# A change to a kernel

A Trainium2 kernel in raw Bass. Each change is traced through the code before it is run; then its result is given, and at the end why.

## The inputs

From the reference program:

~~~python
D_MODEL = 1024
BATCH = 1
SEQ = 512
DEPTH = 2
CHUNK = 64
HEAD_DIM = 64
GROUP_WIDTH = D_MODEL // 4
N_HEADS = GROUP_WIDTH // HEAD_DIM
ROPE_THETA = 10000.0
NEG_INF = -1e30
A_PREV_CHUNKS = 8
REL_CLIP = 128
MLA_NOPE_DIM = HEAD_DIM
MLA_ROPE_DIM = HEAD_DIM // 2
MLA_V_DIM = HEAD_DIM
MLA_Q_RANK = 192
MLA_KV_RANK = 128
Q_BLOCK = 128
SWA_WINDOW = 128
SWA_PREV_CHUNKS = SWA_WINDOW // CHUNK
SWA_KV_HEADS = 2
MEM_LEN = 256
MEM_HEADS = 4
SPLIT_WIDTHS = (
    GROUP_WIDTH, GROUP_WIDTH, GROUP_WIDTH, GROUP_WIDTH,
    MLA_Q_RANK, MLA_KV_RANK, MLA_ROPE_DIM, GROUP_WIDTH,
    GROUP_WIDTH, SWA_KV_HEADS * HEAD_DIM, SWA_KV_HEADS * HEAD_DIM, GROUP_WIDTH,
    GROUP_WIDTH, GROUP_WIDTH,
)
PROJ_WIDTH = sum(SPLIT_WIDTHS)
MIX_WIDTH = D_MODEL
FOURIER_WIDTH = MIX_WIDTH // 2
N_HEADS_2 = (MIX_WIDTH - FOURIER_WIDTH) // HEAD_DIM
N_KV_HEADS = 2
KV_GROUP = N_HEADS_2 // N_KV_HEADS
WINDOW = 128
BLOCK = 128
D_FF = 2816
CONV_WIDTH = 3
EPS = 1e-6
def setup_inputs(seed=0):
    out = dict(first_inputs(seed))
    for name, value in second_inputs(seed + 1).items():
        if name != "x":
            out[name + "_2"] = value
    return out
def setup_inputs(seed=0):
    import zlib
    import numpy as np
    out = dict(_drawn_inputs(seed))
    spreads = {}
    factors = {'rel_bias': 5.623,
     'mla_q_norm': 8.0,
     'w_uq': 2.736,
     'mla_kv_norm': 8.0,
     'swa_sinks': 8.0,
     'norm1_2': 3.302,
     'b_fourier_2': 3.193,
     'q_norm_2': 7.105,
     'k_norm_2': 7.786,
     'sink_2': 8.0,
     'g_fourier_out_2': 6.106,
     'g_attn_out_2': 5.27,
     'norm2_2': 5.481,
     'conv_b_2': 5.363}
    for name, (base, spread) in spreads.items():
        noise = np.random.default_rng([zlib.crc32(name.encode()), seed]).standard_normal(out[name].shape)
        drawn = base * np.exp(spread * noise) if base else spread * noise
        out[name] = __import__('jax').numpy.asarray(drawn.astype(out[name].dtype))
    for name, factor in factors.items():
        out[name] = (out[name] * factor).astype(out[name].dtype)
    return out
~~~

## The kernel

This version passes the check below. Parts that the changes do not touch are left out, as marked.

~~~python
from contextlib import ExitStack
import numpy as np
import concourse.bass as bass
from concourse import mybir
ALU = mybir.AluOpType
ACT = mybir.ActivationFunctionType
AX = mybir.AxisListType
F32 = mybir.dt.float32
F32R = mybir.dt.float32r
I32 = mybir.dt.int32
P = 128
DEPTH = 2
TOK = 512
DM = 1024
KD = DM // P
TT = TOK // P
HD = 64
# ... lines 18 to 30 left out
RING = 4
# ... lines 32 to 37 left out
def b1_chunk(l, k):
    return 2 * k if l == 0 and k < 2 else l * B1_CHUNKS + 2 + k
def b2_chunk(l, k):
    return B2_FIRST + l * B2_CHUNKS + k
def segments():
# ... lines 43 to 46 left out
    for l in range(DEPTH):
        if l:
# ... lines 49 to 52 left out
            segs.append((b2_chunk(l, 8), 4, SLOT, "mixed", row + 8, True, PIECES))
        c = b2_chunk(l, 12)
# ... lines 55 to 62 left out
W_IN_TILES = ["aq0", "aq1", "ak0", "ak1", "av0", "av1", "ag0", "ag1", "mq0", "mq1", "mg0", "mg1",
              "bkv", "bq0", "bq1", "ck", "cq0", "cq1", "cv", None, None, None, "cg0", "cg1", "bg0", "bg1"]
# ... lines 65 to 67 left out
def fourier_units(l):
    units = []
    for n in range(2, 2 * TT):
        units += [[], [("u", l, n % TT, n // TT)]]
    units += [[], [("A", l, 1, 0)]] + [[("A", l, cs, i)] for cs, i in ((0, 0), (1, 1), (0, 1))]
    units += [[("pq", l, n)] for n in range(5)]
    for o in range(4):
        units += [[("yP", l, o)], [("yQ", l, o)]]
    return units
def b1_units(l):
    units = []
    for t in ("bkv", "bq0", "bq1", "ck"):
        units += [[], [], [], [("w", l, t)]]
    units += [[("lat_ms", l)]] + [[], [], [], [("w", l, "cq0")]]
    units += [[("lat_q", l), ("lat_kv", l)]] + [[], [], [], [("w", l, "cq1")]] + [[], [], [], [("w", l, "cv")]]
# ... lines 83 to 88 stand in the diff
        units += [[]] * 7 + [[("w", l, t)]]
    return units
def units_in_step(block, t):
    return 3 if block == 1 and t < 4 else 2
def ring_plan():
    plan, uses, at, places = {}, [0] * 8, [0], [0]
    def take(*names, banks=range(RING)):
        for name in names:
            b = banks[at[0] % len(banks)]
            take_on(b, name)
            at[0] += 1
# ... lines 100 to 105 left out
    def interleave(pairs, units, block):
        n, left = 0, list(units)
        for t in range(len(pairs) + 2):
            if t < len(pairs):
                for it in pairs[t]:
                    plan[("S", it["n"])] = (None, pair_bank(it), uses[pair_bank(it)])
            if t >= 2 and (t - 2) % TT == TT - 1:
                take_on(n % 2, ("bc", pairs[t - 2][0]["o"]))
                n += 1
            if 1 <= t <= len(pairs):
                for it in pairs[t - 1]:
# ... lines 117 to 122 left out
    for l in range(DEPTH):
        for s in range(2):
            take(*[("w", l, t) for t in W_IN_TILES[2 * s:2 * s + 2]])
            if l == 0:
                take(*[(("mk", "mv")[s], l, t) for t in range(2)])
        take(*[("w", l, t) for t in W_IN_TILES[4:AHEAD]], ("tv", l, "av0"), ("tv", l, "av1"))
        interleave(pairs_block1(l), b1_units(l), 1)
        take(*[("wout", l, t) for t in range(KD)])
        ahead = l + 1 < DEPTH
        take(*[("mk", l + 1, 0)] * ahead, ("mean", l), ("mean_bc", l), *[("mk", l + 1, 1), ("mv", l + 1, 0)] * ahead, ("var", l), ("ln_bc", l),
             *[("mv", l + 1, 1)] * ahead)
# ... lines 134 to 143 stand in the diff
        take(*[("wo", l, t) for t in range(KD)])
        for h, (f0, nf) in enumerate(HALVES):
            for f in range(f0, f0 + nf):
                take(("gate", l, f))
                if f == 1:
                    take_on(5, ("inv_bc", 2 * l + 1))
                take(("val", l, f))
                if f == 0:
                    take_on(4, ("ms", 2 * l + 1))
            take(*[("down", l, h, t) for t in range(KD)])
# ... lines 154 to 190 left out
def build(nc, dram, out):
# ... lines 192 to 194 left out
    with ctx:
# ... lines 196 to 210 left out
        probs = place("probs", [P, 3, TOK], F32)
        probs_t = place("probs_t", [P, 2, TOK], F32)
        tmp = place("tmp", [P, 4, TOK], F32)
        pos_i = place("pos_i", [P, TOK], I32, at[0] - 4 * TOK * 4)
        ident = place("ident", [P, P], F32)
# ... lines 216 to 230 left out
        rtok = place("rtok", [P, 8], F32)
# ... lines 232 to 241 left out
        qb, kb, vb = place1("qb", [P, 4, TOK]), place1("kb", [P, 4, TOK]), place1("vb", [P, TT, 256])
        qc, kc, vc = place1("qc", [P, 2, TOK]), place1("kc", [P, TOK]), place1("vc", [P, TT, P])
        qm = place1("qm", [P, 2, TOK])
        raw = place1("raw", [P, 3, TOK])
# ... lines 246 to 261 left out
        q2, k2, v2 = place1("q2", [P, 4, TOK]), place1("k2", [P, TOK]), place1("v2", [P, TT, P])
# ... lines 263 to 274 left out
        banks = [ctx.enter_context(nc.psum_tensor(f"ring{i}", [P, 512], F32)) for i in range(RING)]
        s_bank = [ctx.enter_context(nc.psum_tensor(f"scores{i}", [P, 512], F32)) for i in range(2)]
        o_bank = [ctx.enter_context(nc.psum_tensor(f"outs{i}", [P, 512], F32)) for i in range(2)]
        banks += s_bank + o_bank
        sems = {}
        def S(name):
            if name not in sems:
                sems[name] = ctx.enter_context(nc.semaphore(name))
            return sems[name]
        class Chain:
            def __init__(self, eng, name):
                self.eng, self.sem, self.n, self.i, self.per = eng, S(name), 0, None, 0
            def step(self, ins):
                self.n += 1
                ins.then_inc(self.sem, 1)
                self.eng.wait_ge(self.sem, self.n if self.i is None else self.i * self.per + self.n)
# ... lines 291 to 298 left out
        def wait_full(eng, name, i=None, per=0):
            v = ring[name][0] + 1
            eng.wait_ge(S("ring_full"), v if i is None else i * per + v)
        def freed(name):
            return S(f"ring_freed{ring[name][1]}")
        def wait_taken(eng, name, i=None, per=0):
            v = ring[name][2] + 1
            eng.wait_ge(freed(name), v if i is None else i * per + v)
# ... lines 307 to 310 left out
        def q_of(it):
            b, t, lo = it["branch"], it["pair"], 64 * it["par"]
            cols = slice(it["qt"] * P, it["qt"] * P + P)
            if b == "B":
                return qb[0:96, it["h"], cols]
            return {"A": qa, "C": qc, "M": qm, "W": q2}[b][lo:lo + 64, t, cols]
        def k_of(it, l):
# ... lines 318 to 324 left out
            return {"C": kc, "W": k2}[b][lo:lo + 64, cols]
        def v_of(it, l, j):
            b, h, kt = it["branch"], it["h"], it["k0"] + j
            if b == "M":
                return vm[:, kt, h * 64:h * 64 + 64]
            if b in "AB":
# ... lines 331 to 337 stand in the diff
                    for k in range(2):
# ... lines 339 to 345 stand in the diff
                            c = c0 + k + s
                            body(c % 2, lambda a, c=c: i * 2 + (c + a), i * 2 + (row + k + s),
                                 lambda a, c=c: i + (c // 2 + a), width, kind, True, by_act, pieces)
                for r in range(k + 2 * pairs, n):
                    c = c0 + r
# ... lines 351 to 356 stand in the diff
                sp.dma_start(w_stage[:, slot, 0:width], dram[kind][row]).then_inc(S(f"w_landed{slot}"), 16)
                if not reuse and slot == 0:
# ... lines 359 to 364 stand in the diff
                for dst, key in ((ident, "ident"), (ones, "ones")):
                    sp.dma_start(dst[:, :], dram[key]).then_inc(S("const_loaded"), 16)
# ... lines 367 to 373 stand in the diff
            def split(slot, chunk, row, use, width, kind, reuse, by_act, pieces):
                if not by_act:
                    pool.wait_ge(S(f"w_landed{slot}"), use(0) * 16 + 16)
                    if reuse:
                        pool.wait_ge(S("w_used"), chunk(-1))
                    for n in range(pieces):
                        cols = slice(n * width // pieces, (n + 1) * width // pieces)
                        ins = nc.gpsimd.tensor_tensor(w_hi[:, slot, cols], w_stage[:, slot, cols],
                                                      one_row[:, 0:1].to_broadcast([P, width // pieces]), ALU.mult)
                    ins.then_inc(S("w_hi_done"), 1)
                if not reuse and slot == 0:
                    return
                source = w_stage[:, slot, :]
                if by_act == "fold":
                    source, width = w_fold, 2 * FOLD_COLS
                    pool.wait_ge(S(f"w_landed{slot}"), use(0) * 16 + 16)
                    for n in range(pieces):
# ... lines 391 to 393 left out
                        ins = nc.gpsimd.tensor_tensor(w_fold[:, mirrored if 2 * n >= pieces else cols], w_stage[:, slot, cols],
                                                      w_stage[:, slot, mirrored], ALU.subtract if 2 * n >= pieces else ALU.add)
                    ins.then_inc(S("w_folded"), 1)
                pool.wait_ge(S("w_hi_done"), chunk(1))
                if not reuse:
                    pool.wait_ge(S("w_split"), 1)
                for n in range(pieces):
                    cols = slice(n * width // pieces, (n + 1) * width // pieces)
                    ins = nc.gpsimd.tensor_tensor(w_lo[:, slot, cols], source[:, cols], w_hi[:, slot, cols].bitcast(F32), ALU.subtract)
                ins.then_inc(S("w_split"), 1)
            stream_loop(pool, split)
        @block.tensor
        def _(pe):
# ... lines 407 to 410 left out
            def mm(o, lhs, rhs, start, stop, last=False):
                ins = nc.tensor.matmul(o, lhs, rhs, start=start, stop=stop, skip_group_check=True)
                if last:
                    ins.then_inc(S("ring_full"), 1)
                elif used[0]:
                    ins.then_inc(S("w_used"), 1)
                    used[0] = False
                return ins
            def r3(o, lh, ll, rh, rl, start, stop, last=False):
                mm(o, ll, rh, start, False)
                mm(o, lh, rl, False, False)
                mm(o, lh, rh, False, stop, last)
            def acquire(name, i=None, per=0):
                v = ring[name][2]
                if v > 0:
                    pe.wait_ge(freed(name), v if i is None else i * per + v)
# ... lines 427 to 439 stand in the diff
                       k == 0, k == KD - 1, k == KD - 1)
            def attention(pairs, l, block, between):
                N = len(pairs)
                for t in range(N + 2):
                    if t < N:
                        it = pairs[t][0]
                        if t == 0 or it["branch"] != pairs[t - 1][0]["branch"]:
                            operands_ready(it, l)
                        for it in pairs[t]:
                            nc.tensor.matmul(acquire(("S", it["n"]))[:, 0:it["nb"] * P], q_of(it), k_of(it, l),
                                             start=True, stop=True, skip_group_check=True).then_inc(S("scores_ready"), 1)
                    if t >= 2:
                        pair = pairs[t - 2]
# ... lines 453 to 459 left out
                        for j in range(it["nb"]):
                            for it in pair:
                                lo = 64 * it["par"]
                                ins = nc.tensor.matmul(o_bank[it["o"] % 2][lo:lo + 64, it["qt"] * P:it["qt"] * P + P], v_of(it, l, j),
                                                       probs_t[:, it["par"], j * P:j * P + P], start=(j == 0), stop=(j == it["nb"] - 1),
                                                       skip_group_check=True)
                                if j == it["nb"] - 1:
                                    ins.then_inc(S("pv_done"), 1)
                    if 1 <= t <= N:
                        for it in pairs[t - 1]:
                            pe.wait_ge(S("exp_done"), it["n"] + 1)
                            o = acquire(("T", it["n"]))
                            for j in range(it["nb"]):
                                ins = nc.tensor.transpose(o[:, j * P:j * P + P], probs[:, it["n"] % 3, j * P:j * P + P], ident[:, :])
                            ins.then_inc(S("ring_full"), 1)
# ... lines 475 to 478 left out
            def spread_heads(o):
                pe.wait_ge(S("inv_ready"), o + 1)
                b = acquire(("bc", o))
                for qt in range(TT):
                    for par in range(2):
                        c = 4 * par + qt
                        ins = nc.tensor.matmul(b[64 * par:64 * par + 64, qt * P:qt * P + P], row_inv[:, o % 2, c:c + 1].to_broadcast([P, HD]),
                                               ident[:, :], start=True, stop=True, skip_group_check=True)
                ins.then_inc(S("ring_full"), 1)
            def operands_ready(it, l):
                if it["branch"] == "W":
                    wait_taken(pe, ("k_bc", l))
                    wait_taken(pe, ("tv2", l))
# ... lines 492 to 497 left out
                if it["branch"] == "C":
                    wait_taken(pe, ("tv", l, "cv"))
                    pe.wait_ge(S("rope_done"), 11 * l + 7)
                if it["branch"] == "B":
                    for name in [("uk", l, h) for h in range(4)] + [("uv", l, t) for t in range(TT)] + [("uq", l, h) for h in range(4)]:
                        wait_taken(pe, name)
                    pe.wait_ge(S("rope_done"), 11 * l + 11)
            def mean(name, col, tiles, ready, first=True, last=True):
                o = acquire(name) if first else bank(name)
                for k, x in enumerate(tiles):
                    ready(k)
                    rows = x.shape[0]
                    for t in range(TT):
                        ins = nc.tensor.matmul(o[:, col + t:col + t + 1], x[:, t * P:t * P + P], ones[0:rows, 0:1],
                                               start=(first and k == 0 and t == 0), stop=(k == len(tiles) - 1), skip_group_check=True)
                if last:
                    ins.then_inc(S("ring_full"), 1)
            def spread(name, r, col):
                o = acquire(name)
                for t in range(TT):
                    ins = nc.tensor.transpose(o[:, t * P:t * P + P], r[:, col + t:col + t + 1].to_broadcast([P, P]), ident[:, :])
                ins.then_inc(S("ring_full"), 1)
            def after(name, first):
                return lambda k: pe.wait_ge(S(name), first + k + 1)
            def transpose_all(name, source, x):
                wait_taken(pe, source)
                o = acquire(name)
                for j in range(TT):
                    ins = nc.tensor.transpose(o[:, j * P:j * P + P], x[:, j * P:j * P + P], ident[:, :])
                ins.then_inc(S("ring_full"), 1)
            def later_projections(l, c0):
# ... lines 529 to 549 left out
                yield from tile("cq0", 4, c, lambda k: slice(k * 256, k * 256 + P))
                pe.wait_ge(S("lat_inv"), l + 1)
                spread(("lat_q", l), rtok, 0)
                spread(("lat_kv", l), rtok, 4)
                yield
                yield from tile("cq1", 4, c, lambda k: slice(k * 256 + P, k * 256 + 2 * P))
# ... lines 556 to 561 left out
                for h in range(4):
                    o = acquire(("uk", l, h))
# ... lines 564 to 567 left out
                transpose_all(("tv", l, "cv"), ("w", l, "cv"), qb[:, 2, :])
                yield
                for t in range(TT):
                    o = acquire(("uv", l, t))
# ... lines 572 to 574 left out
                    if t % 2 == 1:
                        yield
                for h in range(4):
                    o = acquire(("uq", l, h))
                    w = slice(h * 96, h * 96 + 96)
                    w1 = slice(384 + h * 96, 384 + h * 96 + 96)
                    r3(o[0:96, :], w_hi[:, c % 2, w], w_lo[:, c % 2, w], lat_h[:, 0, :], lat_l[:, 0, :], True, False)
# ... lines 582 to 587 stand in the diff
                o = acquire(("u", l, t, ch))
                for k in range(KD):
                    if halves and k == KD // 2:
                        yield
                    r3(o[:, 0:256], xh[:, k, t * P:t * P + P], xl[:, k, t * P:t * P + P],
                       w_hi[:, c % 2, k * 256:k * 256 + 256], w_lo[:, c % 2, k * 256:k * 256 + 256],
                       k == 0, k == KD - 1, k == KD - 1)
            def fourier(l, c0):
                for n in range(2, 2 * TT):
                    if n == TT:
                        begin_chunk(c0 + 4)
                    yield from u_tile(l, c0 + 3 + n // TT, n % TT, n // TT, halves=True)
# ... lines 600 to 604 left out
                def sequence_transform(cs, i, last=True):
                    pe.wait_ge(S("u_split"), 2 * TT * l + TT * (i + 1))
                    o = acquire(("A", l, cs, i))
# ... lines 608 to 673 left out
            for l in range(DEPTH):
# ... lines 675 to 684 left out
                with pe.Fori(0, AHEAD // 4 - 1) as i:
                    for s in range(2, 4):
                        begin_chunk(i * 2 + (c0 + s))
                        for t in range(2):
                            proj(("w", l, W_IN_TILES[2 * s + t]), (c0 + s) % 2, t, i, 1)
                pe.wait_ge(S("const_loaded"), 16 * 4)
                for t in range(2):
                    transpose_all(("tv", l, f"av{t}"), ("w", l, f"av{t}"), qb[:, t, :])
                attention(PAIRS[l], l, 1, later_projections(l, c0))
                c = c0 + 13
                with pe.Fori(0, 2) as i:
                    for s in range(2):
                        begin_chunk(i * 2 + (c + s))
                        for t in range(2):
                            o = acquire(("wout", l, 2 * s + t), i, 1)
# ... lines 700 to 709 left out
                spread(("mean_bc", l), stat, 0)
                if ahead:
                    memory(l + 1, 0, 1)
                    memory(l + 1, 1, 0)
                mean(("var", l), 0, [g[:, k, :] for k in range(0, KD, 2)], after("centred_sum", KD // 2 * l))
                pe.wait_ge(S("ln_inv"), l + 1)
                spread(("ln_bc", l), rtok, 0)
                if ahead:
# ... lines 718 to 742 stand in the diff
                for t in (0, 1, 2, 3, 4):
# ... lines 744 to 749 stand in the diff
                    o = acquire(("hmt", l))
                    for j in range(TT):
                        ins = nc.tensor.transpose(o[:, j * P:j * P + P], probs[:, 0, j * P:j * P + P], ident[:, :])
                    ins.then_inc(S("ring_full"), 1)
                begin_chunk(c0 + 3)
                for _ in u_tile(l, c0 + 3, 0, 0):
                    pass
# ... lines 757 to 760 left out
                o = acquire(("k_bc", l))
                for j in range(TT):
                    for h in range(2):
                        ins = nc.tensor.matmul(o[h * HD:h * HD + HD, j * P:j * P + P], head_inv[:, 4, j, h:h + 1].to_broadcast([P, HD]),
                                               ident[:, :], start=True, stop=True, skip_group_check=True)
                ins.then_inc(S("ring_full"), 1)
# ... lines 767 to 770 left out
                spread(("yf_bc", l), rtok, 0)
                spread(("ya_bc", l), rtok, 4)
# ... lines 773 to 785 left out
                for h, (f0, nf) in enumerate(HALVES):
                    first = 0
                    if h == 0:
# ... lines 789 to 794 left out
                        proj(("gate", l, 1), (c + 1) % 2, 0)
                        pe.wait_ge(S("norm_inv"), 2 * l + 2)
                        spread(("inv_bc", 2 * l + 1), rtok, 0)
                        proj(("val", l, 1), (c + 1) % 2, 1)
                    with pe.Fori(0, (nf - first) // 2) as i:
                        for s in range(2):
                            f = f0 + first + s
                            begin_chunk(i * 2 + (c + first + s))
                            proj(("gate", l, f), (c + first + s) % 2, 0, i, 1)
                            proj(("val", l, f), (c + first + s) % 2, 1, i, 1)
                    c += nf
                    pe.wait_ge(S("act_split"), FT * l + f0 + nf - 2)
                    with pe.Fori(0, 2) as i:
                        for s in range(4):
                            begin_chunk(i * 4 + (c + s))
                            o = acquire(("down", l, h, s), i, 1)
# ... lines 811 to 815 left out
                                   k == 0, k == nf - 1, k == nf - 1)
                    c += KD
        @block.scalar
        def _(act):
            A = nc.scalar.activation
            chain = Chain(act, "act_chain")
            def load(dst, src, name):
# ... lines 823 to 832 stand in the diff
                first, last = (0, width) if half is None else (half * width // 2, (half + 1) * width // 2)
                source = w_stage[:, c % 2, :] if folded is None else w_fold
                if half != 1:
                    if folded is None:
                        act.wait_ge(S(f"w_landed{c % 2}"), c // 2 * 16 + 16)
                    else:
# ... lines 839 to 841 left out
                ins = A(w_hi[:, c % 2, first:last], source[:, first:last], ACT.Copy)
                if half != 0:
                    ins.then_inc(S("w_hi_done"), 1)
# ... lines 845 to 858 left out
            def take_memory(l, half, t):
                name = (("mk", "mv")[half], l, t)
                wait_full(act, name)
                A((km, vm)[half][:, t, :], bank(name)[:, 0:MEM], ACT.Copy).then_inc(freed(name), 1)
# ... lines 863 to 896 left out
            def evac(name, dst, func=ACT.Copy, rows=slice(0, P), cols=slice(0, TOK), **kw):
                wait_full(act, name)
                A(dst, bank(name)[rows, cols], func, **kw).then_inc(freed(name), 1)
            for l in range(DEPTH):
                def w(t):
                    return ("w", l, t)
# ... lines 903 to 929 left out
                for t in range(2):
                    evac(w(f"mg{t}"), g[:, 6 + t, :], ACT.Silu)
                def token_major(name, dst):
                    wait_full(act, name)
                    A(dst, bank(name)[:, :].rearrange("p (j c) -> p j c", j=TT), ACT.Copy).then_inc(freed(name), 1)
                for t in range(2):
                    token_major(("tv", l, f"av{t}"), va[:, :, t * P:t * P + P])
                def later_projections():
                    slot = [0]
                    def until(n):
                        while slot[0] < n:
                            slot[0] += 1
                            yield
                    def round_halves(n, c):
                        for half in range(2):
                            yield from until(n + half)
                            round_chunk(c, half=half)
                    for n, k, name, rows, sq_rows in ((3, 2, "bkv", P, P), (7, 0, "bq0", P, P), (11, 1, "bq1", 96, 64)):
                        if name != "bq0":
                            yield from round_halves(n - 3, b1_chunk(l, 7 if name == "bkv" else 8))
                        yield from until(n)
                        wait_full(act, w(name))
                        chain.step(A(raw[0:rows, k, :], bank(w(name))[0:rows, :], ACT.Copy))
                        A(tmp[0:sq_rows, k, :], bank(w(name))[0:sq_rows, :], ACT.Square).then_inc(freed(w(name)), 1)
                    yield from until(15)
                    evac(w("ck"), kc[:, :])
                    yield from until(16)
                    round_chunk(b1_chunk(l, 9), half=0)
                    wait_full(act, ("lat_ms", l))
                    chain.step(A(stat[:, 0:4], bank(("lat_ms", l))[:, 0:4], ACT.Sqrt, bias=V("eps6"), scale=1024.0 / 192))
# ... lines 960 to 973 stand in the diff
                        act.wait_ge(S("lat_normed"), 3 * l + k + 1)
                        A(lat_h[0:rows, j, :], raw[0:rows, j, :], ACT.Copy).then_inc(S("lat_hi"), 1)
                    yield from until(25)
# ... lines 977 to 984 stand in the diff
                    evac(w("cv"), qb[:, 2, :])
                    for n in range(2):
                        yield from until(30 + n)
                        round_chunk(b1_chunk(l, 11), half=n)
                        for h in (2 * n, 2 * n + 1):
                            evac(("uk", l, h), kb[0:64, h, :], rows=slice(0, 64))
                    yield from until(32)
                    token_major(("tv", l, "cv"), vc[:, :, :])
                    for n in range(2):
                        yield from until(33 + n)
                        for t in (2 * n, 2 * n + 1):
                            evac(("uv", l, t), vb[:, t, :], cols=slice(0, 256))
                    for n in range(2):
# ... lines 998 to 1021 stand in the diff
                if ahead:
                    load(mem_f[:, :, :], dram["mem"], "mem_loaded")
                    load_bias(l + 1)
                round_chunk(b1_chunk(l, 14))
                round_chunk(b1_chunk(l, 15))
                if ahead:
                    split_memory(l + 1)
                round_chunk(b1_chunk(l, 16))
                if ahead:
                    for half in range(2):
                        round_chunk(mem_chunk(l + 1, half))
                    take_memory(l + 1, 0, 0)
                else:
                    act.wait_ge(S("rope_done"), 11 * DEPTH)
                    load(cos64[:, :], dram["cos_w"], "tables_loaded")
                    load(sin64[:, :], dram["sin_w"], "tables_loaded")
                    load(head_ones[:, :], dram["head_ones"], "tables_loaded")
# ... lines 1039 to 1041 left out
                if ahead:
                    take_memory(l + 1, 0, 1)
                    round_chunk(b1_chunk(l + 1, 0))
                    take_memory(l + 1, 1, 0)
                evac(("var", l), stat[:, 4:8], ACT.Sqrt, cols=slice(0, 4), bias=V("eps5"))
# ... lines 1047 to 1053 left out
                if ahead:
                    take_memory(l + 1, 1, 1)
                    round_chunk(b1_chunk(l + 1, 1))
# ... lines 1057 to 1059 left out
            for l in range(DEPTH):
                def norm_std(name, n=4, scale=1.0):
                    wait_full(act, name)
                    A(stat[:, 0:n], bank(name)[:, 0:n], ACT.Sqrt, bias=V("eps6"), scale=scale).then_inc(freed(name), 1)
                norm_std(("ms", 2 * l))
                for t in range(5):
                    name = ("q", l, t) if t < 4 else ("k", l)
                    wait_full(act, name)
# ... lines 1068 to 1082 stand in the diff
                def u_side(n):
                    name = ("u", l, n % TT, n // TT)
                    wait_full(act, name)
                    A(eo[:, n % 2, 0, :], bank(name)[:, P:2 * P], ACT.Copy, scale=rtok[:, n % TT:n % TT + 1]).then_inc(S("u_side"), 1)
                def parts(tile, n):
                    return tile[:, n % TT, :].rearrange("p (s c) -> p s c", s=2)[:, :, n // TT * P:n // TT * P + P]
                def u_hi(n):
# ... lines 1090 to 1093 left out
                round_chunk(b2_chunk(l, 4))
                def fourier():
                    for n in range(2, 2 * TT):
                        if n == 2:
                            u_hi(0)
                        if n in (4, 5):
                            round_chunk(b2_chunk(l, 5), half=n - 4)
# ... lines 1101 to 1106 left out
                    round_chunk(b2_chunk(l, 6))
# ... lines 1108 to 1113 left out
                    for n in range(5):
                        name, rows = ("pq", l, n), slice(0, P if n < 4 else 1)
                        wait_full(act, name)
                        A(pq_h[rows, n, :], bank(name)[rows, 0:SEQF], ACT.Copy).then_inc(S("pq_hi"), 1)
# ... lines 1118 to 1209 left out
        def _(dve):
# ... lines 1211 to 1261 left out
            def rope(swapped, x, rows, cosine, sine, outs, sem):
                v.tensor_tensor(swapped, swapped, sine[rows, :], ALU.mult).then_inc(S("sine_part"), 1)
# ... lines 1264 to 1266 left out
                for dst in outs:
                    v.tensor_tensor(dst, x, swapped, ALU.add).then_inc(S(sem), 1)
# ... lines 1269 to 1335 left out
            def x_lo(k, gain=None):
                dve.wait_ge(S("x_hi"), KD * x_stage[0] + k + 1)
                if gain is None:
                    ins = v.tensor_tensor(xl[:, k, :], xt[:, k, :], xh[:, k, :].bitcast(F32), ALU.subtract)
                else:
                    ins = v.scalar_tensor_tensor(out=xl[:, k, :], in0=xt[:, k, :], scalar=V(gain, k), in1=xh[:, k, :].bitcast(F32),
                                                 op0=ALU.mult, op1=ALU.subtract)
                ins.then_inc(S("x_split"), 1)
                if k == KD - 1:
                    x_stage[0] += 1
            for l in range(DEPTH):
# ... lines 1347 to 1351 left out
                def later_projections():
                    slot = [0]
                    def until(n):
                        while slot[0] < n:
                            slot[0] += 1
                            yield
                    yield from until(16)
                    wait_taken(dve, ("lat_ms", l))
                    v.reciprocal(rtok[:, :], stat[:, :]).then_inc(S("lat_inv"), 1)
# ... lines 1361 to 1365 left out
                    v.scalar_tensor_tensor(out=raw[0:64, 1, :], in0=raw[0:64, 1, :], scalar=V(("gq", l), 1, 1, slice(0, 64)),
# ... lines 1367 to 1371 left out
                    v.scalar_tensor_tensor(out=raw[:, 2, :], in0=raw[:, 2, :], scalar=V(("gkv", l)), in1=bank(name)[:, :],
# ... lines 1373 to 1375 left out
                    yield from until(22)
                    dve.wait_ge(S("ck_swapped"), 64 * (l + 1))
                    rope(tmp[:, 3, :], kc[:, :], full, cos64, sin64, [kc[:, :]], "rope_done")
                    dve.wait_ge(S("kr_swapped"), 32 * (l + 1))
                    rope(tmp[rr, 2, :], raw[rr, 1, :], rr, cos32, sin32, [kb[rr, h, :] for h in range(4)], "rope_done")
                    yield from until(25)
                    dve.wait_ge(S("pv_done"), 64 * l + 16)
                    for k, (j, rows) in enumerate(((0, P), (1, 64), (2, P))):
                        dve.wait_ge(S("lat_hi"), 3 * l + k + 1)
                        v.tensor_tensor(lat_l[0:rows, j, :], raw[0:rows, j, :], lat_h[0:rows, j, :].bitcast(F32), ALU.subtract).then_inc(S("lat_split"), 1)
                    yield from until(27)
                    dve.wait_ge(S("cq0_swapped"), 64 * (l + 1))
                    rope(tmp[:, 0, :], qc[:, 0, :], full, cos64, sin64, [qc[:, 0, :]], "rope_done")
                    yield from until(32)
                    dve.wait_ge(S("cq1_swapped"), 64 * (l + 1))
                    rope(tmp[:, 1, :], qc[:, 1, :], full, cos64, sin64, [qc[:, 1, :]], "rope_done")
                    for h in range(4):
                        yield from until(41 + h // 2)
                        if h == 0:
# ... lines 1395 to 1401 stand in the diff
                    if n in (0, 2):
                        for t in range(2):
                            wait_taken(dve, ("w", l, f"{'am'[n // 2]}g{t}"))
                    if n == 4:
                        dve.wait_ge(S("gates_ready"), l + 1)
                        wait_taken(dve, ("w", l, "cg1"))
# ... lines 1408 to 1449 left out
                v.reciprocal(rtok[:, 0:4], stat[:, 4:8]).then_inc(S("ln_inv"), 1)
# ... lines 1451 to 1463 left out
            for l in range(DEPTH):
                def norm_inv(n):
                    wait_taken(dve, ("ms", n))
                    v.reciprocal(rtok[:, 0:4], stat[:, 0:4]).then_inc(S("norm_inv"), 1)
                    name = ("inv_bc", n)
                    wait_full(dve, name)
                    v.tensor_copy(tmp[:, 0, :], bank(name)[:, :]).then_inc(freed(name), 1)
# ... lines 1471 to 1486 left out
                def scaled(t):
                    name = ("q", l, t) if t < 4 else ("k", l)
                    dve.wait_ge(S("head_sq"), 5 * l + t + 1)
                    v.scalar_tensor_tensor(out=q2[:, t, :] if t < 4 else k2[:, :], in0=bank(name)[:, :], scalar=V(("qn" if t < 4 else "kn", l)),
                                           in1=tmp[:, 0, :], op0=ALU.mult, op1=ALU.mult).then_inc(freed(name), 1)
                def rotated(t):
                    dve.wait_ge(S(f"q_swapped{t // 2}" if t < 4 else "k_swapped"), 64 * (l + 1))
# ... lines 1494 to 1505 left out
                v.tensor_tensor(tmp[:, 3, :], bank(name)[:, :], tmp[:, 0, :], ALU.mult).then_inc(freed(name), 1)
# ... lines 1507 to 1523 left out
                v.tensor_tensor(k2[:, :], k2[:, :], bank(name)[:, :], ALU.mult).then_inc(freed(name), 1)
                def u_fold(n):
                    name, t = ("u", l, n % TT, n // TT), n % TT
                    dve.wait_ge(S("u_side"), 2 * TT * l + n + 1)
                    for part, op in ((1, ALU.add), (2, ALU.subtract)):
                        ins = v.scalar_tensor_tensor(out=eo[:, n % 2, part, :], in0=bank(name)[:, 0:P], scalar=rtok[:, t:t + 1],
                                                     in1=eo[:, n % 2, 0, :], op0=ALU.mult, op1=op)
                    ins.then_inc(freed(name), 1)
# ... lines 1532 to 1538 left out
                def fourier():
# ... lines 1540 to 1556 left out
                    for n in range(5):
                        name, rows = ("pq", l, n), slice(0, P if n < 4 else 1)
# ... lines 1559 to 1584 left out
                v.reciprocal(rtok[:, :], stat[:, :]).then_inc(S("mix_inv"), 1)
# ... lines 1586 to 1606 left out
                for h, (f0, nf) in enumerate(HALVES):
                    def glu(i, first):
                        for s in range(2):
                            f = FT * l + f0 + first + s
                            for kind, c in (("gate", 0), ("val", 1)):
                                name = (kind, l, f0 + first + s)
                                wait_full(dve, name, i, 4)
                                v.tensor_tensor(bank(name)[:, :], bank(name)[:, :], tmp[:, 0, :], ALU.mult).then_inc(S("normed"), 1)
# ... lines 1615 to 1651 left out
def head_cols(heads, first=0):
# ... lines 1653 to 1655 left out
def layouts(i):
# ... lines 1657 to 1659 left out
    mixed = []
    mem_kv = lambda l, half: padded(tiles_of(x["w_mem_kv"][l][:, half * 256:half * 256 + 256]))
    c_order = [0, 2, 1, 3]
    for l in range(DEPTH):
        w = x["w_in"][l]
        cols = {}
        for name, first in (("aq", 0), ("ak", 256), ("av", 512), ("ag", 768), ("bg", 1376), ("mq", 2400), ("mg", 2656)):
            for t in range(2):
                cols[f"{name}{t}"] = w[:, first + t * P:first + t * P + P]
        for name, first in (("cq", 1632), ("cg", 2144)):
# ... lines 1670 to 1675 left out
        uq = x["w_uq"][l]
# ... lines 1677 to 1687 left out
        rows = np.concatenate([np.arange(512), head_cols(c_order, 512), np.arange(768, 1024)])
# ... lines 1689 to 1785 left out
~~~

## The check

Each version is built for the chip and then run in the instruction-level simulator with its race detector on. The run must end, and the outputs must be finite and agree with the reference within bounds. A version can fail by a data race, a semaphore race, a deadlock, NaN or inf, wrong values, a read of memory that it has not written, or a refusal by the build. The simulator fills memory that was never written with NaN and refuses most reads of bytes that still belong to an earlier tile.

## Change 1, to the kernel above

~~~diff
--- before.py
+++ after.py
@@ -83,6 +83,7 @@
     units += [[("uk", l, 0), ("uk", l, 1)], [("uk", l, 2), ("uk", l, 3)], [("tv", l, "cv")]]
     for name in ("uv", "uq"):
         units += [[(name, l, 0), (name, l, 1)], [(name, l, 2), (name, l, 3)]]
+    units += [[]]
     for t in ("cg0", "cg1"):
         units += [[], [], [], [("w", l, t)]]
     for t in ("bg0", "bg1"):
@@ -134,10 +135,9 @@
     for l in range(DEPTH):
         take(("q", l, 0), ("q", l, 1))
         take_on(4, ("ms", 2 * l))
-        take(("q", l, 2))
         take_on(5, ("inv_bc", 2 * l))
-        take(("q", l, 3), ("k", l), ("v", l))
-        for b, name in ((2, ("tv2", l)), (3, ("hms", l)), (0, ("u", l, 0, 0)), (5, ("hmt", l)), (1, ("u", l, 1, 0)), (4, ("k_bc", l))):
+        take(("q", l, 2), ("q", l, 3), ("k", l), ("v", l))
+        for b, name in ((3, ("hms", l)), (2, ("tv2", l)), (0, ("u", l, 0, 0)), (5, ("hmt", l)), (1, ("u", l, 1, 0)), (4, ("k_bc", l))):
             take_on(b, name)
         interleave(pairs_block2(l), fourier_units(l), 2)
         take(("mix_ms", l), ("yf_bc", l), ("ya_bc", l))
@@ -331,7 +331,7 @@
                 return {"A": va, "B": vb}[b][:, kt, h * 64:h * 64 + 64]
             return {"C": vc, "W": v2}[b][:, kt, it["par"] * 64:it["par"] * 64 + 64]
         block = ctx.enter_context(nc.Block())
-        def stream_loop(eng, body):
+        def stream_loop(eng, body, written_out=False):
             for c0, n, width, kind, row, by_act, pieces in segments():
                 k = 0
                 if n == 2 or c0 == 0:
@@ -339,7 +339,7 @@
                         c = c0 + k
                         body(c % 2, lambda a, c=c: c + a, row + k, lambda a, c=c: c // 2 + a, width, kind, c >= 2, by_act, pieces)
                     k = 2
-                pairs = (n - k) // 2
+                pairs = 0 if written_out and kind == "mixed" else (n - k) // 2
                 if pairs:
                     with eng.Fori(0, pairs) as i:
                         for s in range(2):
@@ -351,6 +351,36 @@
                     body(c % 2, lambda a, c=c: c + a, row + r, lambda a, c=c: c // 2 + a, width, kind, True, by_act, pieces)
         @block.sync
         def _(sp):
+            def swap_halves(dst, src, rows, half, name):
+                for first in range(rows.start, rows.stop, 2 * half):
+                    for a, b in ((first, first + half), (first + half, first)):
+                        sp.dma_start(dst[a:a + half], src[b:b + half]).then_inc(S(name), 16)
+            def swaps_behind(c):
+                for l in range(DEPTH):
+                    if c == b1_chunk(l, 10):
+                        wait_taken(sp, ("w", l, "ck"))
+                        wait_full(sp, ("lat_ms", l))
+                        swap_halves(tmp[:, 3, :], kc[:, :], slice(0, P), 32, "ck_swapped")
+                        swap_halves(tmp[:, 2, :], raw[:, 1, :], slice(64, 96), 16, "kr_swapped")
+                    if c == b1_chunk(l, 11):
+                        for t in range(2):
+                            wait_taken(sp, ("w", l, f"cq{t}"))
+                            swap_halves(tmp[:, t, :], qc[:, t, :], slice(0, P), 32, f"cq{t}_swapped")
+                    if c == b1_chunk(l, 13):
+                        for h in range(4):
+                            wait_taken(sp, ("uq", l, h))
+                        sp.wait_ge(S("rope_done"), 11 * l + 7)
+                        swap_halves(tmp[:, :, :], qb[:, :, :], slice(64, 96), 16, "uq_swapped")
+                    if c == b2_chunk(l, 3):
+                        for t in range(2):
+                            wait_taken(sp, ("q", l, t))
+                        swap_halves(g[:, 0:2, :], q2[:, 0:2, :], slice(0, P), 32, "q_swapped0")
+                    if c == b2_chunk(l, 4):
+                        for t in (2, 3):
+                            wait_taken(sp, ("q", l, t))
+                        swap_halves(g[:, 2:4, :], q2[:, 2:4, :], slice(0, P), 32, "q_swapped1")
+                        wait_taken(sp, ("k", l))
+                        swap_halves(g[:, 4, :], k2[:, :], slice(0, P), 32, "k_swapped")
             def load(slot, chunk, row, use, width, kind, reuse, by_act, pieces):
                 if reuse:
                     sp.wait_ge(S("w_split"), chunk(-1))
@@ -359,6 +389,8 @@
                     sp.dma_start(mem_f[:, :, :], dram["mem"]).then_inc(S("mem_loaded"), 16)
                 elif not reuse:
                     load_constants()
+                if kind == "mixed":
+                    swaps_behind(chunk(0))
             def load_constants():
                 sp.dma_start(vec[:, :], dram["vec"]).then_inc(S("vec_loaded"), 16)
                 sp.dma_start(pos_i[:, :], bass.AP(dram["pos"].tensor, 0, [[0, P], [1, TOK]])).then_inc(S("pos_loaded"), 16)
@@ -367,7 +399,7 @@
                 sp.dma_start(masks[:, :, :], dram["masks"]).then_inc(S("const_loaded"), 16)
                 sp.dma_start(convw[:, :, :, :], dram["convw"]).then_inc(S("const_loaded"), 16)
                 sp.dma_start(bias_r[:, :, :], bass.AP(dram["relb"].tensor, 1, [[1, P], [BIAS_ROW, 4], [1, TOK]])).then_inc(S("bias_loaded"), 16)
-            stream_loop(sp, load)
+            stream_loop(sp, load, written_out=True)
         @block.gpsimd
         def _(pool):
             pool.wait_ge(S("one_row_set"), 1)
@@ -427,13 +459,15 @@
                 return bank(name)
             def wtile(arr, slot, k, t):
                 return arr[:, slot, k * 256 + t * P:k * 256 + t * P + P]
-            def proj(name, slot, t, i=None, per=0, ready=None, halves=False):
+            def proj(name, slot, t, i=None, per=0, ready=None, halves=False, midway=None):
                 o = acquire(name, i, per)
                 for k in range(KD):
                     if halves and k == 0:
                         pe.wait_ge(S("first_split"), 1)
                     if halves and k == KD // 2:
                         pe.wait_ge(S("w_split"), 1)
+                    if midway is not None and k == KD // 2:
+                        midway()
                     if ready is not None:
                         pe.wait_ge(S("x_split"), ready + k + 1)
                     r3(o[:, :], wtile(w_hi, slot, k, t), wtile(w_lo, slot, k, t), xh[:, k, :], xl[:, k, :],
@@ -582,6 +616,7 @@
                     r3(o[0:96, :], w_hi[0:64, c % 2, w1], w_lo[0:64, c % 2, w1], lat_h[0:64, 1, :], lat_l[0:64, 1, :], False, True, True)
                     if h % 2 == 1:
                         yield
+                yield
                 yield from pair_of_tiles(CHUNK_CG)
                 yield from pair_of_tiles(CHUNK_BG, 8)
             def u_tile(l, c, t, ch, halves=False):
@@ -718,25 +753,20 @@
                     memory(l + 1, 1, 1)
             for l in range(DEPTH):
                 c0 = b2_chunk(l, 0)
+                def spread_norm():
+                    pe.wait_ge(S("norm_inv"), 2 * l + 1)
+                    spread(("inv_bc", 2 * l), rtok, 0)
                 for t in range(4):
                     c = c0 + t // 2
                     if t % 2 == 0:
                         begin_chunk(c)
-                    proj(("q", l, t), c % 2, t % 2, ready=KD * (DEPTH + 2 * l) if t == 0 else None)
+                    proj(("q", l, t), c % 2, t % 2, ready=KD * (DEPTH + 2 * l) if t == 0 else None, midway=spread_norm if t == 2 else None)
                     if t == 1:
                         mean(("ms", 2 * l), 0, [g[:, 0, :]], after("sq_sum", (KD - 1) * (2 * l + 1) - 1))
-                    if t == 2:
-                        pe.wait_ge(S("norm_inv"), 2 * l + 1)
-                        spread(("inv_bc", 2 * l), rtok, 0)
                 c = c0 + 2
                 begin_chunk(c)
                 proj(("k", l), c % 2, 0)
                 proj(("v", l), c % 2, 1)
-                wait_taken(pe, ("v", l))
-                o = acquire(("tv2", l))
-                for j in range(TT):
-                    ins = nc.tensor.transpose(o[:, j * P:j * P + P], tmp[:, 3, j * P:j * P + P], ident[:, :])
-                ins.then_inc(S("ring_full"), 1)
                 o = acquire(("hms", l))
                 pe.wait_ge(S("head_sq"), 5 * (l + 1))
                 pe.wait_ge(S("tables_loaded"), 48)
@@ -744,6 +774,11 @@
                     g0 = 32 * (t % 4)
                     ins = nc.tensor.matmul(o[g0:g0 + 32, :], head_ones[:, 2:34] if t < 4 else head_ones[:, 0:32], head_sq(t),
                                            start=(t < 4), stop=(t > 0), skip_group_check=True)
+                ins.then_inc(S("ring_full"), 1)
+                wait_taken(pe, ("v", l))
+                o = acquire(("tv2", l))
+                for j in range(TT):
+                    ins = nc.tensor.transpose(o[:, j * P:j * P + P], tmp[:, 3, j * P:j * P + P], ident[:, :])
                 ins.then_inc(S("ring_full"), 1)
                 def head_columns():
                     wait_taken(pe, ("hms", l))
@@ -823,10 +858,6 @@
                 act.dma_start(dst, src).then_inc(S(name), 16)
             for k in range(0, KD, 2):
                 load(xt[:, k:k + 2, :], dram["x"][:, k:k + 2, :], f"x_loaded{k // 2}")
-            def swap_halves(dst, src, rows, half, name):
-                for first in range(rows.start, rows.stop, 2 * half):
-                    for a, b in ((first, first + half), (first + half, first)):
-                        act.dma_start(dst[a:a + half], src[b:b + half]).then_inc(S(name), 16)
             def load_bias(l):
                 load(bias_r[:, :, :], bass.AP(dram["relb"].tensor, l * 4 * BIAS_ROW + 1, [[1, P], [BIAS_ROW, 4], [1, TOK]]), "bias_loaded")
             def round_chunk(c, width=SLOT, half=None, folded=None):
@@ -960,14 +991,8 @@
                     evac(("lat_ms", l), stat[:, 4:8], ACT.Sqrt, cols=slice(4, 8), bias=V("eps6"), scale=1024.0 / 128)
                     yield from until(17)
                     round_chunk(b1_chunk(l, 9), half=1)
-                    wait_taken(act, w("ck"))
-                    swap_halves(tmp[:, 3, :], kc[:, :], slice(0, P), 32, "ck_swapped")
-                    swap_halves(tmp[:, 2, :], raw[:, 1, :], slice(64, 96), 16, "kr_swapped")
                     yield from until(20)
                     evac(w("cq0"), qc[:, 0, :], scale=0.125)
-                    yield from until(21)
-                    wait_taken(act, w("cq0"))
-                    swap_halves(tmp[:, 0, :], qc[:, 0, :], slice(0, P), 32, "cq0_swapped")
                     yield from until(24)
                     act.wait_ge(S("pv_done"), 64 * l + 16)
                     for k, (j, rows) in enumerate(((0, P), (1, 64), (2, P))):
@@ -977,8 +1002,6 @@
                     evac(w("cq1"), qc[:, 1, :], scale=0.125)
                     yield from until(26)
                     round_chunk(b1_chunk(l, 10), half=0)
-                    wait_taken(act, w("cq1"))
-                    swap_halves(tmp[:, 1, :], qc[:, 1, :], slice(0, P), 32, "cq1_swapped")
                     yield from until(27)
                     round_chunk(b1_chunk(l, 10), half=1)
                     yield from until(29)
@@ -998,24 +1021,19 @@
                         yield from until(35 + n)
                         for h in (2 * n, 2 * n + 1):
                             evac(("uq", l, h), qb[0:96, h, :], rows=slice(0, 96), scale=SCALE_B)
-                    yield from until(37)
-                    for h in range(4):
-                        wait_taken(act, ("uq", l, h))
-                    act.wait_ge(S("rope_done"), 11 * l + 7)
-                    swap_halves(tmp[:, :, :], qb[:, :, :], slice(64, 96), 16, "uq_swapped")
                     yield from round_halves(38, b1_chunk(l, 12))
-                    yield from until(40)
+                    yield from until(41)
                     evac(w("cg0"), g[:, 4, :])
-                    yield from until(44)
+                    yield from until(45)
                     evac(w("cg1"), g[:, 5, :], ACT.Silu)
                     wait_taken(act, w("cg0"))
                     A(g[:, 4, :], g[:, 4, :], ACT.Silu).then_inc(S("gates_ready"), 1)
                     yield from round_halves(46, b1_chunk(l, 13))
                     for t in range(2):
-                        yield from until(52 + 8 * t)
+                        yield from until(53 + 8 * t)
                         evac(w(f"bg{t}"), g[:, 2 + t, :], ACT.Silu)
                     for n in range(7):
-                        yield from until(61 + n // 2)
+                        yield from until(62 + n // 2)
                         split_out(l, n)
                 attention(PAIRS[l], l, 1, lambda it: None, lambda it: split_out(l, 7) if it["o"] % 8 == 7 else None, later_projections())
                 ahead = l + 1 < DEPTH
@@ -1068,15 +1086,10 @@
                     A(head_sq(t), bank(name)[:, :], ACT.Square).then_inc(S("head_sq"), 1)
                     if t in (1, 3):
                         round_chunk(b2_chunk(l, 2 + t // 2))
-                        for n in (t - 1, t):
-                            wait_taken(act, ("q", l, n))
-                        swap_halves(g[:, t - 1:t + 1, :], q2[:, t - 1:t + 1, :], slice(0, P), 32, f"q_swapped{t // 2}")
-                wait_taken(act, ("k", l))
-                swap_halves(g[:, 4, :], k2[:, :], slice(0, P), 32, "k_swapped")
+                evac(("hms", l), probs[:, 0, :])
                 name = ("tv2", l)
                 wait_full(act, name)
                 A(v2[:, :, :], bank(name)[:, :].rearrange("p (j c) -> p j c", j=TT), ACT.Copy).then_inc(freed(name), 1)
-                evac(("hms", l), probs[:, 0, :])
                 act.wait_ge(S("head_ms"), l + 1)
                 chain.step(A(head_inv[:, 0:4, :, :], head_inv[:, 0:4, :, :], ACT.Sqrt, bias=V("eps6x64"), scale=64.0))
                 A(head_inv[:, 4, :, :], head_inv[:, 4, :, :], ACT.Sqrt, bias=V("eps6")).then_inc(S("head_std"), 1)
@@ -1395,7 +1408,7 @@
                             dve.wait_ge(S("uq_swapped"), 32 * (l + 1))
                         rope(tmp[rr, h, :], qb[rr, h, :], rr, cos32, sin32, [qb[rr, h, :]], "rope_done")
                     for n in range(7):
-                        yield from until(61 + n // 2)
+                        yield from until(62 + n // 2)
                         out_lo(l, n)
                 def scale_gate(it):
                     n, tile, name = it["o"] % 8, it["tile"], ("bc", it["o"])
~~~

### Trace

1. Hunks in order.
   - `b1_units`: one empty unit after the `uv`/`uq` units.
   - `ring_plan`: `inv_bc` (bank 5) goes before `q2`; `hms` (bank 3) goes before `tv2` (bank 2).
   - `stream_loop`: new `written_out`, which unrolls "mixed" segments.
   - SP: `swap_halves` moves here, with `swaps_behind(c)` after each mixed load. It touches `tmp`, `g`, `kc`, `raw`, `qc`, `qb`, `q2`, `k2` and the `*_swapped` semaphores.
   - PE: `proj` gains `midway`, one `yield` is added, `spread_norm` runs inside `q2`, and `hms` precedes `tv2`.
   - ACT: swaps and their waits are removed; slots 40, 44, 52, 60, 61 become 41, 45, 53, 61, 62; `hms` is evacuated before `tv2`.
   - DVE: `out_lo` moves from slot 61 to 62.

2. Does unrolling keep the chunk list? With `pairs = 0`, `for r in range(k + 2 * pairs, n)` runs r = k..n-1 with `c = c0 + r` and `row + r`, reuse True. The first two chunks of a segment starting at 0 still go through the k loop. `chunk(0)` is then a plain integer, so `c == b1_chunk(l, 10)` compares integers. Pool keeps its Fori; both make the same sequence of chunks. Some of `segments()` is left out, so the kind of each swap chunk is not all visible. Same list.

3. Unit numbering. `bkv` 0-3, `bq0` 4-7, `bq1` 8-11, `ck` 12-15, `lat_ms` 16, `cq0` 17-20, lat spreads 21, `cq1` 22-25, `cv` 26-29, `uk` 30-31, `tv` 32, `uv` 33-34, `uq` 35-36. The empty unit is 37; then `cg0` ends at 41, `cg1` at 45, `bg0` at 53, `bg1` at 61. ACT uses 41, 45, `53 + 8 * t`, which match. The PE `yield` stands after the `uq` loop's last yield, so unit 37 is empty there too. The plan and the PE agree.

4. Do slots 62 to 65 still exist? Eight tiles per layer times four query tiles give 32 steps with pairs; with 3 units for t < 4 and 2 after, slots reach at least 12 + 2·28 = 68. The last `62 + n // 2` is 65, so it fits.

5. Could ACT's rounding at 38 or 46 now wait on PE work that waits on ACT? Chunk 12's rounding needs its w_hi slot free. If that is signalled by the first `mm` of `cg`, that is now unit 38 instead of 37; chunk 13 likewise needs unit 46 instead of 45. Slots 38 and 39 share step 17, and 46 and 47 share step 21, so ACT waits on the PE's same slot, as every `evac` at the last unit of its tile does. PE unit 38 needs chunk 11 split, rounded at slots 30 and 31; unit 46 needs chunk 12, rounded at 38 and 39. No cycle appears.

6. Gates against attention. Branch C's first gate tile is complete near step 21; `gates_ready` comes from ACT slot 45, step 20. Branch B's scores start at step 24; its rope runs on DVE slots 41 and 42, steps 18 and 19. `bg1` at slot 61 is step 28, before the last tile is complete. In time.

7. SP at chunk 10 of a layer. Its load waits for `w_split` at `chunk(-1)`, the split of chunk 8. It then waits for `ck` taken (chunk 7's tile, ACT slot 15) and `lat_ms` full (unit 16). Neither needs chunk 11, which is queued behind. Chunk 9, rounded by ACT at slots 16 and 17, was loaded earlier. DVE's `ck_swapped` wait at slot 22 is satisfied without anything later.

8. Is the SP ordered for data there? `kc` is written by the ACT instruction that increments the `ck` bank's `freed`. `raw[64:96, 1]` was written before the Square on `bq1`, with `chain.step` between, and ACT's later `ck` increment follows it. `tmp[:, 2]` holds the `bkv` square, read by the PE for `lat_ms`; `wait_full(sp, ("lat_ms", l))` closes that write-after-read. That wait does for the swaps what the one in ACT's own stream did before they moved. It covers `tmp[:, 0]` and `tmp[:, 1]` for the later swaps too.

9. Chunk 11. The load needs chunk 9 split, rounded by slot 17. `cq0` and `cq1` are taken at ACT slots 20 and 25. DVE waits at 27 and 32. ACT's slot 24 waits for `lat_normed`; DVE's earlier work needs only chunk 10's swaps. Chunk 12 behind it is first needed at slot 38. No cycle.

10. Chunk 13. The load needs chunk 11 split (slot 31), then four `uq` evacuations (slots 35, 36) and `rope_done >= 11 * l + 7`. Per layer, before the `uq` ropes, the counter gets 1 from `kc`, 4 from `kb`, 1 + 1 from `qc`: exactly 7, so every earlier reader of `tmp` swapped halves is finished. DVE reaches 7 at slot 32 and waits for `uq_swapped` at 41. Chunk 14 is rounded only after attention.

11. Semaphore totals. 128 rows with half 32 give two `first` values and two DMAs each: 64 per layer for ck, cq0, cq1, q0, q1 and k. Rows 64 to 96 with half 16 give 32 for kr and uq. The waits are `64 * (l + 1)` and `32 * (l + 1)`. The Trainium skill's DMA page says only the full increment means all data landed, and each wait asks for the full cumulative count. Two swaps into one counter come a layer apart, with DVE's wait and rope between. Closed.

12. Block 2, chunk 3. The load waits for chunk 1's split, then for `q0`, `q1` taken. Those come from DVE `scaled`, after `head_sq` and `inv_bc`. PE produces `inv_bc` midway in `q2`, which uses chunk 1. The write of `g[:, 0:2]` follows the PE's read of `g[:, 0]` for `ms`: `ms` full, ACT `norm_std`, DVE `norm_inv`, `scaled`, SP. Ordered.

13. Chunk 4. It needs chunk 2's split; ACT rounds chunk 2 at t = 1, which requires PE progress into `q2` at most. The swap of `q2`, `q3` precedes the wait for `k`, so a DVE order with `rotated(2)` before `scaled(4)` would also proceed. `k` needs chunk 2 on the PE. ACT's rounding of chunk 3 at t = 3 finds it loaded. Closed.

14. Does `midway` disturb `q2`? It runs at k = 4, between matmuls of an accumulation in q2's ring bank, while the transposes write bank 5. The skill's PSUM page says clearing covers only the output's own bank, so the partial sum stays. `norm_inv` depends on `ms`, queued before `q2`. The first `mm` of `q2` has already given the `w_used` increment. `inv_bc` fills before `q2`, as the plan now numbers it.

15. `hms` and `tv2`: plan, PE and ACT all have `hms` first. Their banks 3 and 2 differ, so per-bank counts stay as before. PE's `hms` waits for `head_sq`, independent of `v`; `tmp[:, 3]` for `tv2` still has `wait_taken(pe, ("v", l))`. ACT writes `probs[:, 0]` after `hms` full, and `head_columns` still waits for `hms` taken.

16. Removed ACT waits (`ck`, `cq0`, `cq1`, `uq`, `rope_done`, `q`, `k`) guarded only the DMAs that left with them. The next ACT lines write `g`, `v2` or `head_inv`, with their own `evac` waits, or round chunks. `wait_taken(act, w("cg0"))` before the in-place Silu stays.

17. Weighing: no step found a fault. The riskiest new access is the SP's write of `tmp[:, 2]` and `tmp[:, 3]` on a queue that no longer carries ACT's order; `wait_full(sp, ("lat_ms", l))` together with `wait_taken(sp, ("w", l, "ck"))` closes it. The remaining doubt is in left-out lines: segment kinds and other users of `tmp`. The forecast is that the version passes.

Verdict before the run: it passes the check (chance of passing: 82 in 100).

### Result

The version passed the check. It also gave the right result on a Trainium2 chip.

## Why change 1 passed

A near version failed with a data race:

~~~text
PsumBankConflict: PSUM bank conflict (core 0): Activation READ(ring2) and the earlier PE WRITE(ring2) both use PSUM bank 2, partitions 0-31, and nothing orders them: the earlier instruction is PE instruction #2792 and engine Activation is only synchronized with PE instructions through #2780.
Prior Instruction I-4371 :  PE Matmult out=[dt.float32@ring2_set:[[512, 128], [1, 512]]] in=[dt.float32r@xh_53_set+3584:[[4096, 128], [1, 512]], dt.float32r@w_hi_49_set+3856:[[4128, 128], [1, 128]]] start_tensor_calc=False stop_tensor_calc=True tile_size=(128, 128) tile_position=(0, 0)  update:S[ring_full]++1
[cut]
~~~

From that version to this one:

~~~diff
--- before.py
+++ after.py
@@ -136,7 +136,6 @@
         take(("q", l, 0), ("q", l, 1))
         take_on(4, ("ms", 2 * l))
-        take(("q", l, 2))
         take_on(5, ("inv_bc", 2 * l))
-        take(("q", l, 3), ("k", l), ("v", l))
+        take(("q", l, 2), ("q", l, 3), ("k", l), ("v", l))
         for b, name in ((3, ("hms", l)), (2, ("tv2", l)), (0, ("u", l, 0, 0)), (5, ("hmt", l)), (1, ("u", l, 1, 0)), (4, ("k_bc", l))):
             take_on(b, name)
~~~

The place most easily broken is the order of fills around `inv_bc`. `wait_full` waits on one shared counter, `ring_full`, for the value `ring[name][0] + 1`, so the plan must list names in the order in which the PE finishes them.

The change calls `midway()` at `k == KD // 2`, k = 4, so the transposes of `spread(("inv_bc", 2 * l), rtok, 0)` increment `ring_full` before the last matmul of `q2`. The plan now matches: `take_on(5, ("inv_bc", 2 * l))` stands before `take(("q", l, 2), ...)`.

The near version listed `q2` first, so `inv_bc`'s increment met the wait meant for `q2`. The message fits exactly. The prior instruction reads `xh` at 3584 = 7 * 512, k = 7, and increments `ring_full`. Activation was synchronized through #2780; #2792 is 12 instructions later, and `q2` has 4 values of k times 3 matmuls left after `midway`. The Activation read is not named; likely it is the `Square` of `("q", l, 2)`.

The rule that a wait on a shared counter needs plan order equal to PE completion order comes from the code. The Trainium skill's PSUM page says that two engines on one bank and quadrant collide, so the near version's fault is a hazard on the chip too; no chip run of it is shown.

The trace in hindsight. Step 14 decided it: "`inv_bc` fills before `q2`, as the plan now numbers it" is the condition whose breach failed the near version. The closing step ranked the swaps' write of `tmp` as riskiest instead; the near run points at the fill order.

Step 16's list of the next ACT lines is too short: after the removed waits ACT also writes `qc` (`evac(w("cq0"), qc[:, 0, :], scale=0.125)`), `lat_h`, `head_sq(t)` and, after `k`, `probs[:, 0, :]`; its conclusion, that the waits guarded only the DMAs, is not contradicted by the run.

Step 5 rested on `begin_chunk` and on `CHUNK_CG`, and step 6 on the order of branches in `PAIRS`, none of them printed. The pass settles for the simulator the open doubts about segment kinds and about other users of `tmp`; the stated chip run gave the right result as well.

To carry over. When a fill of one PSUM bank is moved into the middle of another's matmul group, and readers wait on one shared counter by planned position, check that the plan lists the names in the order of their final increments, not of their first writes.
